# A change to a kernel

A Trainium2 kernel in raw Bass. Each change is traced through the code before it is run; then its result is given, and at the end why.

## The inputs

From the reference program:

~~~python
D_MODEL = 1024
BATCH = 1
SEQ = 512
DEPTH = 1
DEC_BATCH = 8
DEC_SEQ = 1
PAST_LEN = 256
PAGE_SIZE = 128
SSD_EXPAND = 2
D_INNER = SSD_EXPAND * D_MODEL
SSD_HEAD_DIM = 64
SSD_HEADS = D_INNER // SSD_HEAD_DIM
SSD_GROUPS = 4
SSD_HPG = SSD_HEADS // SSD_GROUPS
SSD_STATE = 128
SSD_CONV = 4
SSD_CONV_DIM = D_INNER + 2 * SSD_GROUPS * SSD_STATE
SSD_CHUNK = 128
NSA_HEADS = 16
NSA_KV_HEADS = 4
NSA_GQ = NSA_HEADS // NSA_KV_HEADS
NSA_HEAD_DIM = 64
CMP_LEN = 32
CMP_STRIDE = 16
CMP_RATIO = CMP_LEN // CMP_STRIDE
CMP_HIDDEN = 2 * NSA_HEAD_DIM
SEL_BLOCK = 64
SEL_TOPN = 16
SEL_FORCE = 1.0e4
WINDOW = 512
QUERY_BLOCK = 128
MEM_TOKENS = 256
MEM_HEADS = 4
MEM_HEAD_DIM = 256
D_FF = 2816
FFN_CONV = 3
ROPE_THETA = 10000.0
EPS = 1e-6
N_BRANCH = 3
IN_SIZES = (D_INNER, SSD_CONV_DIM, SSD_HEADS, NSA_HEADS * NSA_HEAD_DIM,
            6 * NSA_KV_HEADS * NSA_HEAD_DIM, 3 * NSA_HEADS, MEM_HEADS * MEM_HEAD_DIM,
            N_BRANCH * D_MODEL)
D_IN_PROJ = sum(IN_SIZES)
~~~

The reference program's inputs, by name, type and shape:

~~~text
x_prompt: float32 [1, 512, 1024]
x_sample: float32 [8, 1, 1024]
cache_nsa_cmp_k: float32 [1, 20, 128, 4, 64]
cache_nsa_cmp_v: float32 [1, 20, 128, 4, 64]
cache_nsa_sel_k: float32 [1, 20, 128, 4, 64]
cache_nsa_sel_v: float32 [1, 20, 128, 4, 64]
state_nsa_win_k: float32 [1, 8, 256, 4, 64]
state_nsa_win_v: float32 [1, 8, 256, 4, 64]
state_ssd_conv: float32 [1, 8, 3, 3072]
state_ssd: float32 [1, 8, 32, 64, 128]
cache_mem_k: float32 [1, 8, 256, 4, 256]
cache_mem_v: float32 [1, 8, 256, 4, 256]
state_ffn_conv: float32 [1, 8, 2, 5632]
page_table: int32 [8, 2]
mem_prompt: float32 [1, 256, 1024]
norm_mix: float32 [1, 1024]
w_in: float32 [1, 1024, 11856]
b_merge: float32 [1, 3, 1024]
ssd_conv_w: float32 [1, 4, 3072]
ssd_conv_b: float32 [1, 3072]
ssd_dt_bias: float32 [1, 32]
ssd_a_log: float32 [1, 32]
ssd_d: float32 [1, 32]
ssd_norm: float32 [1, 2048]
w_ssd_o: float32 [1, 2048, 1024]
nsa_q_norm: float32 [1, 64]
nsa_k_norm: float32 [1, 3, 64]
cmp_k_pe: float32 [1, 32, 64]
cmp_k_w1: float32 [1, 2048, 128]
cmp_k_w2: float32 [1, 128, 64]
cmp_v_pe: float32 [1, 32, 64]
cmp_v_w1: float32 [1, 2048, 128]
cmp_v_w2: float32 [1, 128, 64]
w_nsa_o: float32 [1, 1024, 1024]
mem_norm: float32 [1, 1024]
w_mem_kv: float32 [1, 1024, 2048]
mem_q_norm: float32 [1, 256]
mem_k_norm: float32 [1, 256]
w_mem_o: float32 [1, 1024, 1024]
w_out: float32 [1, 1024, 1024]
norm_ffn: float32 [1, 1024]
w_up: float32 [1, 1024, 5632]
ffn_conv_w: float32 [1, 3, 5632]
ffn_conv_b: float32 [1, 5632]
w_down: float32 [1, 2816, 1024]
~~~

## The kernel

This version passes the check below. Parts that the changes do not touch are left out, as marked.

~~~python
from contextlib import ExitStack
import numpy as np
import concourse.bass as bass
from concourse import mybir
F32 = mybir.dt.float32
F32R = mybir.dt.float32r
BF16 = mybir.dt.bfloat16
I32 = mybir.dt.int32
ACT = mybir.ActivationFunctionType
ALU = mybir.AluOpType
AX_X = mybir.AxisListType.X
P = 128
D_MODEL = 1024
SEQ = 512
DEC = 8
COLS = SEQ + DEC
PAST = 256
PAGE = 128
PAGES = PAST // PAGE
KC = D_MODEL // P
TT = SEQ // P
D_INNER = 2048
DI = D_INNER // P
SSD_HEADS = 32
GROUPS = 4
HPG = SSD_HEADS // GROUPS
# ... lines 27 to 29 left out
XBC = (D_INNER + 2 * GROUPS * STATE) // P
HEADS = 16
KV = 4
GQ = HEADS // KV
HD = 64
CMP_LEN = 32
CMP_STRIDE = 16
NCP = SEQ // CMP_STRIDE - 1
NCS = PAST // CMP_STRIDE - 1
MEM = 256
MEM_HEADS = 4
D_FF = 2816
FC = D_FF // P
FCONV = 3
# ... lines 44 to 46 left out
ROWS = DEC * HEADS
PROMPT = slice(0, SEQ)
SAMPLE = slice(SEQ, COLS)
class Order:
    def __init__(self, eng, sem):
        self.eng, self.sem, self.base, self.n = eng, sem, 0, 0
# ... lines 53 to 63 left out
class Stage:
    taken = []
    def __init__(self, nc, ctx):
        self.nc, self.ctx = nc, ctx
    def sb(self, name, shape, dt=F32):
        return self.ctx.enter_context(self.nc.sbuf_tensor(name, shape, dt))
    def here(self):
        return -(-self.nc.sbuf_base // 32) * 32
    def over(self, name, shape, dt, offset):
        return self.nc.alloc_sbuf_tensor_at(name, shape, dt, offset=offset)
    def ps(self, name, shape):
        return self.ctx.enter_context(self.nc.psum_tensor(name, shape, F32))
    def sem(self, name):
        sem = self.nc.alloc_semaphore(name)
        Stage.taken.append(sem)
        return sem
    @staticmethod
    def hold(semaphores):
        for sem in semaphores:
            Stage.taken.remove(sem)
    @staticmethod
    def retire_semaphores(nc):
        nc.clear_and_free_semaphores(Stage.taken)
        Stage.taken.clear()
        nc.all_engine_barrier()
# ... lines 89 to 96 left out
class SplitWeights:
    def __init__(self, s, name, w_dram, raw=None, rings_of=None):
        self.w, self.kin, self.tiles = w_dram, w_dram.shape[2], w_dram.shape[0]
# ... lines 100 to 109 left out
        self.begun = False
# ... lines 111 to 121 left out
        self.begun = True
# ... lines 123 to 136 left out
        self.begun = True
        self.load(sp)
        self.begun = False
# ... lines 140 to 167 left out
    def write_ahead(self, act, i, u, last):
        for b in range(u * self.per, (u + 1) * self.per):
# ... lines 170 to 175 stand in the diff
    def write_low_of(self, pool, i, u):
        pool.wait_ge(self.high, i * 2 + (u + 1))
        pool.tensor_tensor(self.ring[:, u, 1], self.raw[:, u], self.ring[:, u, 0].bitcast(F32),
                           ALU.subtract).then_inc(self.low, 1)
# ... lines 180 to 190 left out
    def multiply_pair(self, pe, out, x, parts, ready):
        for k in range(KC):
            pe.wait_ge(ready, k + 1)
# ... lines 194 to 235 left out
def norm_columns(nc, name, src, src_dram, dst, gain, ones, eps, chunks, parts, width, following):
    with ExitStack() as ctx:
# ... lines 238 to 283 left out
        def _(dve):
# ... lines 285 to 289 left out
            for k in range(chunks):
# ... lines 291 to 294 left out
                if k:
# ... lines 296 to 302 stand in the diff
    turns = (2 + DI + XBC) // 2
    assert Z_FIRST + 2 * rounds == DI and lead + SIX * rounds == 2 * turns
    with ExitStack() as ctx:
        s = Stage(nc, ctx)
# ... lines 307 to 309 left out
        pp = s.ps("ssd_pp", [P, 2, 2, 512])
# ... lines 311 to 317 stand in the diff
        x_landed = [s.sem(f"nx_landed{n}") for n in range(PIECES)]
        first_landed, rest_landed = s.sem("consts_first"), s.sem("consts_rest")
        squared, summed, logged, scaled, normed, high, low = (s.sem("nx_" + v) for v in (
            "squared", "summed", "logged", "scaled", "normed", "high", "low"))
        state_landed, evacuated, convolved = s.sem("ssd_state_landed"), s.sem("ssd_evacuated"), s.sem("ssd_convolved")
        dve_order, stored, silu_done = s.sem("ssd_dve"), s.sem("ssd_stored"), s.sem("ssd_silu_done")
        block = ctx.enter_context(nc.Block())
        @block.sync
        def _(sp):
            sp.dma_start(tiles_of_c[0][:], d["consts_first"]).then_inc(first_landed, 16)
# ... lines 328 to 332 left out
            steps.load(sp)
            sp.dma_start(conv_s[:], d["ssd_state_conv"]).then_inc(state_landed, 16)
# ... lines 335 to 347 stand in the diff
                with pe.Fori(first, stop) as i:
# ... lines 349 to 358 left out
            pe.wait_ge(rest_landed, 16)
# ... lines 360 to 365 left out
        def _(act):
            act.dma_start(tiles_of_c[1][:], d["consts_rest"]).then_inc(rest_landed, 16)
# ... lines 368 to 384 left out
            act.wait_ge(rest_landed, 16)
# ... lines 386 to 430 left out
        def _(dve):
# ... lines 432 to 449 left out
            dve.wait_ge(rest_landed, 16)
# ... lines 451 to 454 left out
            def convolve(t, b, q):
# ... lines 456 to 469 left out
                dve.tensor_copy(at(tails, t), pad[:, b, SEQ:SEQ + CONV - 1]).then_inc(convolved, 1)
# ... lines 471 to 476 left out
                o.leave(rounds)
# ... lines 478 to 483 stand in the diff
        self.d, self.c, self.dt_raw, self.dxs = d, c, dt_raw, dxs
        self.ec, self.wend, self.cdec, self.log_dt_cum, self.dtr = ec, wend, cdec, log_dt_cum, dtr
# ... lines 486 to 496 left out
        self.dve_order, self.act_order, self.pe_order, self.ready, self.exped, self.expand_landed, self.rows_stored = (
            s.sem("dt_" + n) for n in ("dve", "act", "pe", "ready", "exped", "expand_landed", "rows_stored"))
# ... lines 499 to 501 left out
    def dve_all(self, dve):
        H = SSD_HEADS
        c, dt_raw, dxs, both, dtar, dts, dta = self.c, self.dt_raw, self.dxs, self.both, self.dtar, self.dts, self.dta
        t, ab, e, sq, p, a, cum, dend = (self.t, self.ab, self.e, self.sq, self.p, self.a, self.cum, self.dend)
        wend, log_dt_cum, dtr, cumt = self.wend, self.log_dt_cum, self.dtr, self.cumt
        act_order, pe_order, ready, exped = self.act_order, self.pe_order, self.ready, self.exped
# ... lines 508 to 538 left out
        dve.tensor_copy(cumt[:], pct[0:H, :]).then_inc(ready, 1)
        dve.wait_ge(exped, 1)
# ... lines 541 to 549 left out
    def act_c(self, act):
        act.wait_ge(self.ready, 1)
        act.activation(self.both[:, 1, :], self.dta[:, SAMPLE], ACT.Exp).then_inc(self.act_order, 1)
    def act_d(self, act):
        act.wait_ge(self.ready, 3)
# ... lines 555 to 557 left out
        act.activation(self.log_dt_cum[:], self.log_dt_cum[:], ACT.Ln).then_inc(self.exped, 1)
        act.dma_start(self.d["cum_rows"].rearrange("k (h i) -> h k i", h=SSD_HEADS),
                      self.cumt[:].rearrange("h (k i) -> h k i", k=TT)).then_inc(self.rows_stored, 16)
    def pe_rows(self, pe):
        H = SSD_HEADS
        pe.wait_ge(self.ready, 1)
# ... lines 564 to 567 left out
    def pe_sums(self, pe):
        tri, ones = self.c["tri"], self.c["ones"]
        pe.wait_ge(self.ready, 2)
        rows = self.dtar[:]
# ... lines 572 to 578 left out
        pe.wait_ge(self.expand_landed, 16)
        for k in range(DI):
# ... lines 581 to 587 stand in the diff
    G2 = GROUPS // 2
    STEPS = GROUPS * TT
    AHEAD = 4
    OUT = 2
    PAIRS = HC // OUT
# ... lines 593 to 599 stand in the diff
        y = s.over("sc_y", [P, HPG, HEAD_P], F32, y_at)
        yx = s.sb("sc_yx", [P, 2, XC, P])
        state = s.sb("sc_state", [P, GROUPS, W])
# ... lines 603 to 609 stand in the diff
        pcb = s.ps("sc_pcb", [P, 4, P])
        px = s.ps("sc_px", [P, HPG, HEAD_P])
        pyd = s.ps("sc_pyd", [P, HPG, HEAD_P])
        pyo = s.ps("sc_pyo", [P, HPG, HEAD_P])
        pst = s.ps("sc_pst", [P, HPG, HEAD_P])
# ... lines 615 to 622 stand in the diff
            "turned", "weighed_d", "gained", "gated", "dve"))
# ... lines 624 to 632 stand in the diff
        def of_state(name, v):
            g, k, _ = where(v)
            h0 = (k % 2) * HC
            return d[name][g * 2 + k // 2, :, h0:h0 + HC, :]
        @block.sync
# ... lines 638 to 647 stand in the diff
                    sp.wait_ge(mixed_up, v + 1)
                    load_rows(v + AHEAD)
                if v + AHEAD == STEPS:
                    sp.wait_ge(conv_stored, 32)
# ... lines 652 to 654 left out
                sp.dma_start(of_state("out_s_ssd", v), ring[:, v % TT]).then_inc(stored[v % TT], 16)
                if v + TT < STEPS:
                    sp.wait_ge(stored[v % TT], 16 * (v // TT + 1))
                    sp.dma_start(ring[:, v % TT], of_state("ssd_state", v + TT)).then_inc(landed[v % TT], 16)
            sp.wait_ge(state_done, STEPS)
            sp.dma_start(d["out_p_ssd"], state[:]).then_inc(prompt_stored, 16)
            for k in range(TT):
                sp.wait_ge(stored[k], 16 * GROUPS)
            sp.wait_ge(prompt_stored, 16)
        @block.gpsimd
# ... lines 665 to 671 stand in the diff
                col = SEQ + g * 2 + k // 2
                for n in range(2):
                    first = DI + n * GROUPS + (k % 2) * G2
                    ins = pool.tensor_tensor(diag[:, v % 2, n], c["ident"][:].unsqueeze(1).broadcast_to([P, G2, P]),
                                             xbct[:, first:first + G2, col:col + 1].broadcast_to([P, G2, P]), ALU.mult)
                ins.then_inc(diag_ready, 1)
            def gate(v):
                g, k, pos = where(v)
# ... lines 680 to 682 left out
            def scale(v):
                g, k, _ = where(v)
                pool.wait_ge(carried, v + 1)
                if k:
                    pool.wait_ge(state_done, v)
                    st = state[:, g].rearrange("p (a b) -> p a b", a=HPG)
                    pool.tensor_tensor(st, st, cdec[:, k, g * HPG:(g + 1) * HPG].unsqueeze(2).broadcast_to(
                        [P, HPG, HEAD_P]), ALU.mult).then_inc(scaled, 1)
            def mix(v):
                pool.wait_ge(taken, v + 1)
# ... lines 693 to 703 stand in the diff
                if v:
                    gate(v - 1)
# ... lines 706 to 713 stand in the diff
                if v + 2 < STEPS:
                    hide_future(v + 2)
                    pool.wait_ge(on_rows, v + 1)
                    diagonals(v + 2)
            gate(STEPS - 1)
        @block.tensor
        def _(pe):
            def front(v):
                g, k, pos = where(v)
                b, cc = xbct[:, DI + g, pos], xbct[:, DI + GROUPS + g, pos]
                if v:
                    pe.wait_ge(ready, v)
# ... lines 726 to 730 left out
                mm.then_inc(fronted, 1)
# ... lines 732 to 745 left out
            for v in range(STEPS):
                g, k, pos = where(v)
# ... lines 748 to 752 left out
                pe.wait_ge(ready, v + 1)
# ... lines 754 to 761 left out
                pe.wait_ge(mixed_up, v + 1)
# ... lines 763 to 769 left out
        def _(act):
            act.preload_act_table(ACT.Exp)
            def times_d(v):
                g, k, pos = where(v)
                if v >= 2:
                    act.wait_ge(gated, v - 1)
                for j in range(XC):
                    ins = act.activation(yx[:, v % 2, j, :], xbct[:, g * XC + j, pos], ACT.Copy,
                                         scale=c["ssd_d"][:, g * XC + j:g * XC + j + 1])
                ins.then_inc(weighed_d, 1)
            def decays(v):
# ... lines 781 to 787 stand in the diff
                g, k, _ = where(v)
                act.wait_ge(fronted, v + 1)
                if v >= 2:
                    act.wait_ge(multiplied, v - 1)
                act.copy(br[:, v % 2], pcb[:, 0:2, :])
                act.copy(xt[:, v % 2], px[:]).then_inc(taken, 1)
            def outers(v):
                g, k, _ = where(v)
                act.wait_ge(on_rows, v + 1)
                for n in range(HC):
                    q = v * PAIRS + n // OUT
                    if n % OUT == 0 and q >= 2:
                        act.wait_ge(stepped, q - 1)
                    ch = (k % 2) * HC + n
                    ins = act.activation(xb[:, q % 2, n % OUT, :], pbs[:, 0, n // (HC // G2)], ACT.Copy,
                                         scale=xdt_s[:, ch, g * 2 + k // 2:g * 2 + k // 2 + 1])
# ... lines 804 to 812 stand in the diff
                    decays(v + 1)
                times_d(v)
                if v + 1 < STEPS:
# ... lines 816 to 822 stand in the diff
            o = Order(dve, dve_order)
            def of_heads(t, v):
                g, k, _ = where(v)
                return t[:, k, g * HPG:(g + 1) * HPG].unsqueeze(2).broadcast_to([P, HPG, HEAD_P])
            def weigh(v):
                dve.wait_ge(taken, v + 1)
                dve.tensor_tensor(xend[:, v % 2], px[:], of_heads(wend, v), ALU.mult).then_inc(ready, 1)
# ... lines 830 to 853 left out
            def add_dx(v):
                dve.wait_ge(turned, v + 1)
                dve.wait_ge(weighed_d, v + 1)
                dve.tensor_tensor(yx[:, v % 2], yx[:, v % 2], pt, ALU.add).then_inc(gained, 1)
            def take_in(v):
# ... lines 859 to 861 left out
                if k:
                    o(dve.tensor_tensor(y[:], pyo[:], of_heads(ec, v), ALU.mult))
                    o.settle()
                    dve.tensor_tensor(y[:], y[:], pyd[:], ALU.add).then_inc(y_done, 1)
                    dve.wait_ge(scaled, g * (TT - 1) + k)
                    dve.tensor_tensor(st, st, pst[:], ALU.add).then_inc(state_done, 1)
                else:
# ... lines 869 to 879 stand in the diff
                    add_dx(v - 1)
                    read_state(v)
                    if v + 1 < STEPS:
# ... lines 883 to 897 stand in the diff
        sq = s.sb("ms_sq", [P, 2, COLS])
# ... lines 899 to 904 left out
        gained, high, low, gated, evacuated, weighed = (s.sem("ms_" + x) for x in (
            "gained", "src_high", "src_low", "gated", "evacuated", "weighed"))
        w.begun = True
        block = ctx.enter_context(nc.Block())
        @block.sync
        def _(sp):
            w.load(sp)
            for b in range(2):
                sp.wait_ge(w.low, w.total - 1 + b)
                following.load_piece(sp, 0, b)
# ... lines 915 to 922 stand in the diff
                if t >= 2:
                    pe.wait_ge(gated, t - 1)
                w.multiply(pe, t // 2, t % 2, lambda m: pg[:, t % 2, m, 0:HALF], h, 0, HALF_PARTS)
            pe.wait_ge(summed, DI)
# ... lines 927 to 930 left out
            pe.wait_ge(low, DI)
# ... lines 932 to 938 left out
        def _(act):
            act.preload_act_table(ACT.Sigmoid)
            def square(k):
                if k >= 3:
                    act.wait_ge(summed, k - 1)
                act.activation(sq[:, k % 2, :] if k else acc[:], zt[:, k, :], ACT.Square).then_inc(squared, 1)
            def take_high(k):
# ... lines 946 to 952 stand in the diff
                w.write_ahead(act, t // 2, t % 2, False)
                w.finished(act, t // 2, t % 2)
                act.activation(halves(mixed[:, t, :]), pg[:, t % 2, :, 0:HALF], ACT.Sigmoid,
                               bias=c["b_merge"][:, t:t + 1]).then_inc(gated, 1)
            take_high(DI - 1)
# ... lines 958 to 968 left out
        def _(dve):
            dve.memset(r[0:1, 0:1], 0.0).then_inc(evacuated, 2)
            dve.memset(r[0:1, 1:2], 0.0).then_inc(summed, 1)
            def take_low(k):
                dve.wait_ge(high, k + 1)
                dve.tensor_tensor(split[:, 1, k, :], zt[:, k, :], split[:, 0, k, :].bitcast(F32), ALU.subtract).then_inc(
                    low, 1)
            for k in range(DI):
                dve.wait_ge(squared, k + 1)
                dve.tensor_scalar(zt[:, k, :], zt[:, k, :], c["ssd_norm"][:, k:k + 1], None, ALU.mult).then_inc(gained, 1)
                if k:
                    dve.wait_ge(summed, k)
                    dve.tensor_tensor(acc[:], acc[:], sq[:, k % 2, :], ALU.add).then_inc(summed, 1)
# ... lines 982 to 994 left out
NR = NQ + KV
CK, CV, SV = NR, NR + 2, NR + 4
CMP_P = KV * NCP
CMP_S = KV * DEC * NCS
QK_SCALE = HD ** -0.5
class CompressedPages:
    def __init__(self, s, d):
        self.d = d
        self.rows = s.sb("cp_rows", [P, 2, DEC * PAGES, KV, CMP_STRIDE // 2, PAGE // CMP_STRIDE])
# ... lines 1004 to 1008 left out
    def load(self, sp, n):
# ... lines 1010 to 1012 left out
        page = sp.value_load(self.table[0:1, n:n + 1], min_val=0, max_val=pools[0].shape[0] - 1)
# ... lines 1014 to 1020 stand in the diff
        r = s.sb("nq_r", [P, COLS])
        n = s.sb("nq_n", [P, 2, COLS])
        t2 = s.sb("nq_t2", [P, COLS])
        assert nc.sbuf_base <= end, (nc.sbuf_base, end)
# ... lines 1025 to 1027 left out
        evacuated, stored, squared, summed, logged, scaled, normed, turned = (s.sem("nq_" + x) for x in (
# ... lines 1029 to 1032 left out
        def turns(eng, turn):
# ... lines 1034 to 1037 left out
            with eng.Fori(NR // 2 + 1, w.tiles // 2 - 1) as i:
                turn(i, (), (), False)
            turn(w.tiles // 2 - 1, (), (), True)
# ... lines 1041 to 1046 stand in the diff
                if t - 2 < DEC * PAGES:
                    pages.load(sp, t - 2)
            sp.wait_ge(rotated, NR)
            sp.dma_start(d["out_k"], qk[:, NQ:NR, :]).then_inc(stored, 16)
# ... lines 1051 to 1073 left out
        def _(act):
# ... lines 1075 to 1077 left out
            def turn(i, norm, rotate, last):
                for u in range(2):
                    t = i * 2 + u
                    if u in norm:
                        act.wait_ge(evacuated, t + 2)
                        act.activation(sq[:], at(qk, t - 1), ACT.Square).then_inc(squared, 1)
                    w.write_ahead(act, i, u, last)
                    if u in norm:
# ... lines 1086 to 1088 left out
                        act.activation(halves(r[:]), pss[:, :, 0:HALF], ACT.Ln, scale=1.0 / HD,
                                       bias=c["eps"][:, 0:1]).then_inc(logged, 1)
# ... lines 1091 to 1099 stand in the diff
            dve.wait_ge(tables_landed, 16 * len(tables))
# ... lines 1101 to 1107 left out
            def rotate_tile(t, u):
                dve.wait_ge(normed, t + 1)
                dve.tensor_tensor(at(qk, t), n[:, u, :], c["cos"][:], ALU.mult).then_inc(times_cos, 1)
# ... lines 1111 to 1113 left out
                dve.tensor_tensor(at(qk, t), at(qk, t), t2[:], ALU.add).then_inc(rotated, 1)
# ... lines 1115 to 1126 left out
            for dst, first, stop in ((qk, NR // 2 + 1, SV // 2), (vt, SV // 2, w.tiles // 2)):
                with dve.Fori(first, stop) as i:
# ... lines 1129 to 1135 stand in the diff
    CHUNKS = PAST // CMP_STRIDE
# ... lines 1137 to 1139 left out
    with ExitStack() as ctx:
        s = Stage(nc, ctx)
# ... lines 1142 to 1148 stand in the diff
        n = s.sb("cm_n", [P, NP_ALL])
# ... lines 1150 to 1155 left out
        pa = s.ps("cm_pa", [P, 2, 512])
# ... lines 1157 to 1163 stand in the diff
        rows_done, rows_out, gates_done, gates_out, gates_laid = (s.sem("tr_" + x) for x in (
            "rows_done", "rows_out", "gates_done", "gates_out", "stored"))
        block = ctx.enter_context(nc.Block())
        parts = ((0, CMP_P), (CMP_P, NP_ALL))
        rows = [(slice(i * P, (i + 1) * P), P) for i in range(TT)] + [(SAMPLE, DEC)]
        def lanes(kind):
            return flat[:, kind, 0:LANES * STEP].rearrange("p (l x) -> p l x", l=LANES)
        def lay_rows(eng, kind, par):
            for kv in range(KV):
                src = qk[(kv % 2) * HD:(kv % 2 + 1) * HD, CK + 2 * kind + kv // 2, PROMPT].rearrange(
                    "p (n l two) -> p l n two", l=LANES, two=2)[:, :, :, par]
                ins = eng.tensor_copy(lanes(kind)[par * HD:(par + 1) * HD, :, kv * 32:(kv + 1) * 32], src)
# ... lines 1176 to 1185 stand in the diff
        def _(pool):
            pool.memset(flat[:, :, LANES * STEP:], 0.0).then_inc(turned[0], 1)
# ... lines 1188 to 1190 left out
        def _(pe):
# ... lines 1192 to 1200 left out
            for kind in range(2):
                pe.wait_ge(w_landed[kind], 16)
# ... lines 1203 to 1212 left out
                pe.wait_ge(pages.landed[kind], 16 * DEC * PAGES)
# ... lines 1214 to 1218 left out
            pe.wait_ge(w2_landed, 16)
            pe.wait_ge(hidden, 2)
            pe.wait_ge(rows_out, 1 + len(rows))
# ... lines 1222 to 1313 left out
def attend_prompt(nc, d, c, qk, vr, gates, kct, vcp, ot, kt_sel, vt, v_landed, following):
    PAIRS = KV // 2
    JOBS = [None] + [(i, (b,)) for i in (3, 2) for b in range(2)] + [(i, (0, 1)) for i in (1, 0)]
# ... lines 1317 to 1320 left out
    with ExitStack() as ctx:
# ... lines 1322 to 1334 left out
        copied, scored, shifted, exped = (s.sem("ap_" + x) for x in ("copied", "scored", "shifted", "exped"))
# ... lines 1336 to 1497 left out
        def _(dve):
# ... lines 1499 to 1551 left out
            def evacuate(g, ch, j, first=False):
# ... lines 1553 to 1556 left out
                rows, w = (slice(0, NCP), SEQ) if j == 0 else (slice(0, P), len(JOBS[j][1]) * width(j))
# ... lines 1558 to 1600 left out
        def _(act):
# ... lines 1602 to 1617 left out
            def evacuate(g, ch, j, first=False):
# ... lines 1619 to 1622 left out
                rows, w = (slice(0, NCP), SEQ) if j == 0 else (slice(0, P), len(JOBS[j][1]) * width(j))
# ... lines 1624 to 1641 left out
def merge_nsa(nc, d, c, w, qk, vr, gates_s, kct, vcs, ot, split, kt, vt, v_landed, h, mixed, mem, squares, mem_split,
# ... lines 1643 to 1647 left out
    with ExitStack() as ctx:
# ... lines 1649 to 1681 left out
        scored, shifted, exped, weighted, turned, taken, valued, summed, o_done, o_turned, dve_steps = (
            s.sem("as_" + x) for x in ("scored", "shifted", "exped", "weighted", "turned", "taken", "valued", "summed",
                                       "o_done", "o_turned", "dve"))
        gated, opened, multiplied, evacuated, high, low, o_placed = (s.sem("mn_" + x) for x in (
            "gated", "opened", "multiplied", "evacuated", "src_high", "src_low", "o_placed"))
# ... lines 1687 to 1691 left out
        def _(sp):
# ... lines 1693 to 1697 left out
            def values(n):
                part = slice(n * DEC // 2, (n + 1) * DEC // 2)
                sp.dma_start(vt[:, part], d["win_v"][:, part]).then_inc(vw_landed, 16)
# ... lines 1701 to 1719 left out
            for b in range(2):
                sp.wait_ge(w.low, w.total - 1 + b)
                following.load_piece(sp, 0, b)
        @block.gpsimd
        def _(pool):
# ... lines 1725 to 1732 stand in the diff
            def gates(t):
# ... lines 1734 to 1753 left out
            def values(b):
                pe.wait_ge(taken, b + 1)
# ... lines 1756 to 1765 left out
            pe.matmul(pcs[:, 0:CMP_S], q64, kct[0:HD, CMP_P:], start=True, stop=True).then_inc(cmp_scored, 1)
# ... lines 1767 to 1879 left out
        def _(dve):
            steps = Order(dve, dve_steps)
# ... lines 1882 to 1892 left out
            def weigh(b):
                dve.wait_ge(exped, b + 1)
                do(dve.reciprocal(st[:, 3:4], st[:, 2:3]))
                do(dve.tensor_tensor(st[:, 3:4], st[:, 3:4], gates_s[:, 1 + b:2 + b], ALU.mult))
                do(dve.tensor_scalar(wt, wt, st[:, 3:4], None, ALU.mult))
                dve.tensor_scalar(wn[:], c["own_seq"][:], wt[:, PAST:PAST + 1], None, ALU.mult).then_inc(weighted, 1)
# ... lines 1899 to 1975 left out
        following.begun = True
def project_mem(nc, d, c, h, mem, mk, mvt, mv, qm, w, ring, landed, following, spare):
    KB = MEM // P
    TILES = 3 * MC
    HEADS_K, JOBS = MEM_HEADS, 2 * MEM_HEADS
    FIRST_V = 2 * MC
    with ExitStack() as ctx:
# ... lines 1983 to 1989 left out
        evacuated, squared, gathered, summed, logged, scaled, normed = (s.sem("mp_" + x) for x in (
            "evacuated", "squared", "gathered", "summed", "logged", "scaled", "normed"))
        rows_done, rows_out, stored = s.sem("mp_rows"), s.sem("mp_rows_out"), s.sem("mp_stored")
# ... lines 1993 to 2009 left out
        def _(sp):
# ... lines 2011 to 2015 left out
            for q in range(MC + SLOTS, TILES):
# ... lines 2017 to 2019 left out
                if u == SLOTS:
                    sp.wait_ge(normed, HEADS_K)
                    sp.dma_start(d["out_mem_k"], mk).then_inc(stored, 16)
                piece(q)
            for b in range(2):
                sp.wait_ge(w.low, w.total - 1 + b)
                following.load_piece(sp, 0, b)
            sp.wait_ge(evacuated, TILES)
            sp.dma_start(d["out_mem_v"], mvt).then_inc(stored, 16)
# ... lines 2029 to 2036 stand in the diff
                pe.wait_ge(evacuated, FIRST_V + t + 1)
# ... lines 2038 to 2061 left out
        def _(act):
# ... lines 2063 to 2084 left out
            following.write_first_after(act, w)
        @block.vector
        def _(dve):
# ... lines 2088 to 2093 stand in the diff
                n, width = len(parts), parts[0].stop
                dve.tensor_copy(dst[:, at_q, :].rearrange("p (a n) -> p a n", a=n), pp[:, q % 2, 0:n, 0:width]).then_inc(
                    evacuated, 1)
                if q + 2 < TILES:
                    w.write_low_of(dve, (q + 2) // 2, q % 2)
# ... lines 2099 to 2107 left out
                if j is not None:
# ... lines 2109 to 2112 left out
                    dve.tensor_tensor(both[:, 0:width], sq[:, 0, 0:width], sq[:, 1, 0:width], ALU.add).then_inc(gathered, 1)
# ... lines 2114 to 2117 left out
        following.begun = True
def memory_branch(nc, d, c, h, om, both, mk, mv, qm, mixed, mixed_split, w, ring, landed, following, gate, spare):
    KB = MEM // P
    QUERIES = 2 * P
    JOBS = MEM_HEADS * TT // 2
    BEFORE = KC - 2
    with ExitStack() as ctx:
# ... lines 2125 to 2143 left out
        scored, shifted, exped, weighted, turned, taken, summed, written, dve_order = (s.sem("mb_" + x) for x in (
# ... lines 2145 to 2148 left out
        gated, opened, src_high, src_low, evacuated, mixed_high, mixed_low = (s.sem("mb_" + x) for x in (
            "gated", "opened", "src_high", "src_low", "evacuated", "mixed_high", "mixed_low"))
        block = ctx.enter_context(nc.Block())
        @block.gpsimd
        def _(pool):
            pool.memset(zeros, 0.0).then_inc(zeroed, 1)
# ... lines 2155 to 2162 stand in the diff
                sp.wait_ge(w.low, q - 1)
                w.load_piece(sp, q // 2, q % 2)
# ... lines 2165 to 2179 left out
        def _(pe):
            ident = c["ident"]
            def gates(t):
# ... lines 2183 to 2185 left out
            def scores(j):
                hd, i0 = j // 2, 2 * (j % 2)
                if j >= 2:
                    pe.wait_ge(exped, j - 1)
# ... lines 2190 to 2194 left out
            def turn_weights(j):
                pe.wait_ge(weighted, j + 1)
                if j:
                    pe.wait_ge(taken, j)
# ... lines 2199 to 2213 left out
            def sample(n):
                q, rows, dst = n % DEC, qd if n < DEC else wd, sample_scores if n < DEC else sample_values
# ... lines 2216 to 2330 left out
        def _(dve):
# ... lines 2332 to 2340 left out
            def weigh(j):
                u = j % 2
                dve.wait_ge(exped, j + 1)
                o(dve.reciprocal(den[:, u], den[:, u]))
                o.settle()
                dve.tensor_tensor(wj[:, u], wj[:, u], den[:, u].unsqueeze(2).broadcast_to([P, 2, MEM]),
                                  ALU.mult).then_inc(weighted, 1)
# ... lines 2348 to 2396 left out
        following.begun = True
def finish_layer(nc, d, c, h, x, split, act_t, w_out, w_up, w_down, spare, end):
    with ExitStack() as ctx:
# ... lines 2400 to 2408 left out
        tails = s.sb("up_tails", [P, FC, 2, FCONV - 1])
        conv_s = s.sb("up_conv_s", [P, FC, 2, DEC * FCONV])
# ... lines 2411 to 2418 left out
        evacuated, convolved, silued, dve_order, state_landed, stored, made, out_high, out_low = (
# ... lines 2420 to 2662 left out
NSA_CONSTANTS = {
# ... lines 2664 to 2674 left out
def build_layer(nc, d):
    both = (PROMPT, SAMPLE)
    Stage.taken.clear()
    with ExitStack() as whole:
        top = Stage(nc, whole)
        c, tiles_of_c = {}, []
# ... lines 2681 to 2684 left out
        mixed, gates_raw = top.sb("mixed", [P, KC, COLS]), top.sb("gates_raw", [3 * HEADS, COLS])
        chunk = 4 * KC * P
        ring_at = (nc.sbuf_usable_end - 6 * chunk) // 32 * 32
        shared = Ring(top.over("mm_raw", [P, 2, KC, P], F32, ring_at + 4 * chunk),
                     top.over("mm_ring", [P, 2, 2, KC, P], F32R, ring_at))
        with ExitStack() as ctx:
            s = Stage(nc, ctx)
            w_ssd_merge, w_qk = (SplitWeights(s, n, d[x], rings_of=shared) for n, x in (("ms", "w_ssd_merge"), ("nq", "w_qk")))
            zt, r = s.sb("zt", [P, DI, COLS]), s.sb("zr", [P, COLS])
            with ExitStack() as inner:
                s = Stage(nc, inner)
                xbct = s.sb("xbct", [P, XBC, COLS])
# ... lines 2697 to 2702 stand in the diff
                    "ec", "wend", "cdec", "log_dt_cum", "dtr"))
                dxs = s.sb("dxs", [P, DI, 2, DEC])
                with ExitStack() as rings:
# ... lines 2706 to 2713 stand in the diff
            ot = s.sb("ot", [P, KC, COLS])
            with ExitStack() as inner:
                s = Stage(nc, inner)
                nsa = {n: s.sb("c_" + n, shape) for n, shape in NSA_CONSTANTS.items()}
                qk_at = s.here()
                qk = s.sb("qk", [P, SV, COLS])
                vr = s.sb("vr", [P, TT + 1, 2 * KV * HD])
                gates, gates_s = s.sb("gates", [P, TT, 3 * HEADS]), s.sb("gates_s", [ROWS, 3])
                kct, vcp, vcs = s.sb("kct", [P, CMP_P + CMP_S]), s.sb("vcp", [P, KV, HD]), s.sb("vcs", [P, KV, HD])
                c.update(nsa)
# ... lines 2724 to 2731 stand in the diff
                kt_sel = s.sb("kt_sel", [P, 2, DEC, PAST + 1])
                vt_at = s.here()
                vt, v_landed = s.sb("as_vt", [P, DEC, PAGES, KV * HD]), s.sem("as_v_landed")
# ... lines 2735 to 2744 left out
            with ExitStack() as branch:
# ... lines 2746 to 2756 left out
                spare = s.sb("mem_spare", [P, 2 * KC * MEM])
# ... lines 2758 to 2769 left out
def tiles(w):
# ... lines 2771 to 2785 left out
def constants():
    f = np.float32
    i = np.arange(P)
    pos = np.concatenate([np.arange(SEQ), np.full(DEC, PAST)]).astype(f)
# ... lines 2790 to 2800 left out
    end = np.arange(NCP) * CMP_STRIDE + CMP_LEN - 1
# ... lines 2802 to 2855 left out
        "w_qk": tiles(np.concatenate([wq, sk, wk, ck, cv, sv, wv], axis=1)),
# ... lines 2857 to 2915 left out
def build_program(nc, arrays):
# ... lines 2917 to 2921 left out
    d["cum_rows"] = nc.dram_tensor("cum_rows", [TT, SSD_HEADS * P], F32, kind="Internal").ap()
# ... lines 2923 to 2931 left out
~~~

## The check

Each version is built for the chip and then run in the instruction-level simulator with its race detector on. The run must end, and the outputs must be finite and agree with the reference within bounds. A version can fail by a data race, a semaphore race, a deadlock, NaN or inf, wrong values, a read of memory that it has not written, or a refusal by the build. The simulator fills memory that was never written with NaN and refuses most reads of bytes that still belong to an earlier tile.

## Change 1, to the kernel above

~~~diff
--- before.py
+++ after.py
@@ -170,6 +170,8 @@
             if not last or b + 2 < 2 * self.per:
                 self.write_high(act, i, b + 2)
     def write_low(self, pool):
+        if self.begun:
+            self.write_low_of(pool, 0, 1)
         with pool.Fori(1 if self.begun else 0, self.total // 2) as i:
             for u in range(2):
                 self.write_low_of(pool, i, u)
@@ -296,7 +298,7 @@
                     split(k - 1)
             split(chunks - 1)
         following.begin(block)
-def project_ssd(nc, d, c, tiles_of_c, h, zt, xbct, tails, conv_s, dt_raw, gates_raw, w, results, scratch, end):
+def project_ssd(nc, d, c, tiles_of_c, h, zt, xbct, tails, conv_s, dt_raw, gates_raw, w, results, scratch, seg, rows_landed, masked):
     Z_FIRST, X_FIRST, SIX = 6, 4, 6
     rounds = (XBC - X_FIRST) // 4
     lead = 2 + Z_FIRST + X_FIRST
@@ -311,7 +313,6 @@
         total = s.ps("nx_total", [P, 2, 512])
         x, sq, n2 = xbct[:, 0:KC, :], acc, pad[:, :, CONV - 1:]
         r = s.sb("nx_r", [P, COLS])
-        assert nc.sbuf_base <= end, (nc.sbuf_base, end)
         PIECES = 4
         QUARTER = KC // PIECES
         steps = StepSizes(s, d, c, dt_raw, *results, scratch, total[0:2 * SSD_HEADS, 0, :], total[:, 1, :])
@@ -335,13 +336,22 @@
             w.begun = True
             w.load(sp)
             w.begun = False
+            sp.wait_ge(steps.rows_stored, 16)
+            for v in range(FIRST_ROWS):
+                sp.dma_start(seg[:, TT // 2 + v].rearrange("p a b -> p (a b)"),
+                             d["cum_rows"][v:v + 1, 0:HPG * P].broadcast_to([P, HPG * P])).then_inc(rows_landed[v], 16)
             sp.wait_ge(convolved, 2 + XBC)
             sp.dma_start(d["out_p_conv"], tails[:]).then_inc(stored, 16)
             sp.dma_start(d["out_s_conv"], conv_s[:]).then_inc(stored, 16)
-            sp.wait_ge(steps.rows_stored, 16)
         @block.gpsimd
         def _(pool):
             w.write_low(pool)
+            pool.wait_ge(rest_landed, 16)
+            for v in range(FIRST_ROWS):
+                at_v = seg[:, TT // 2 + v]
+                pool.wait_ge(rows_landed[v], 16)
+                pool.tensor_tensor(at_v, at_v, c["ssd_mask"][:].unsqueeze(1).broadcast_to([P, HPG, P]),
+                                   ALU.add).then_inc(masked, 1)
         @block.tensor
         def _(pe):
             def some(first, stop):
@@ -478,6 +488,7 @@
     return stored
 LOG1P_TERMS = 7
 TINY = 2.0e-38
+FIRST_ROWS = 2
 class StepSizes:
     def __init__(self, s, d, c, dt_raw, ec, wend, cdec, log_dt_cum, dtr, dxs, scratch, pct, pex):
         H = SSD_HEADS
@@ -581,7 +592,7 @@
             mm = pe.matmul(self.pex[:, k * 2 * DEC:(k + 1) * 2 * DEC], self.expand[:, k * P:(k + 1) * P],
                            self.both[:].rearrange("p a b -> p (a b)"), start=True, stop=True)
         mm.then_inc(self.pe_order, 1)
-def scan(nc, d, c, xbct, zt, dxs, ec, wend, cdec, log_dt_cum, scratch, y_at, ring_at, following, conv_stored):
+def scan(nc, d, c, xbct, zt, dxs, ec, wend, cdec, log_dt_cum, scratch, y_at, seg, ring_at, following, conv_stored, rows_landed, masked, spare):
     W = HPG * HEAD_P
     XC = W // P
     HC = DI // 2
@@ -593,7 +604,6 @@
     with ExitStack() as ctx:
         s = Stage(nc, ctx)
         br = s.sb("sc_br", [P, 2, 2, P])
-        seg = s.over("sc_seg", [P, AHEAD, HPG, P], F32, ring_at)
         m = s.sb("sc_m", [P, 2, HPG, P])
         xt = s.sb("sc_xt", [P, 2, HPG, HEAD_P])
         xend = s.sb("sc_xend", [P, 2, HPG, HEAD_P])
@@ -603,7 +613,7 @@
         diag = s.sb("sc_diag", [P, 2, 2, G2, STATE])
         hc = s.sb("sc_hc", [P, HC, STATE])
         xdt_s = s.sb("sc_xdt_s", [P, DI, DEC])
-        y_s = s.sb("sc_y_s", [P, DEC, DI])
+        y_s, xd = s.sb("sc_y_s", [P, DEC, DI]), spare[:, 0:DI * DEC].rearrange("p (k s) -> p k s", k=DI)
         assert nc.sbuf_base <= ring_at, (nc.sbuf_base, ring_at)
         ring = scratch[:].rearrange("p a b -> p (a b)")[:, 0:TT * HC * STATE].rearrange(
             "p (u k n) -> p u k n", u=TT, k=HC)
@@ -615,8 +625,8 @@
         pbs = s.ps("sc_pbs", [P, 2, G2, STATE])
         xb = s.ps("sc_xb", [P, 2, 4, STATE])
         pt = pyd[:].rearrange("p a b -> p (a b)").rearrange("p (j n) -> p j n", j=XC)
-        masked, exped, fronted, taken, ready, mixed_up = (s.sem("sc_" + x) for x in (
-            "masked", "exped", "fronted", "taken", "ready", "mixed_up"))
+        exped, fronted, taken, ready, mixed_up = (s.sem("sc_" + x) for x in (
+            "exped", "fronted", "taken", "ready", "mixed_up"))
         carried, multiplied, scaled, y_done, state_done = (s.sem("sc_" + x) for x in (
             "carried", "multiplied", "scaled", "y_done", "state_done"))
         turned, weighed_d, gained, gated, dve_order = (s.sem("sc_" + x) for x in (
@@ -624,9 +634,10 @@
         diag_ready, on_rows, outer, stepped, read_out = (s.sem("sc_" + x) for x in (
             "diag_ready", "on_rows", "outer", "stepped", "read_out"))
         landed, stored = [s.sem(f"sc_landed{u}") for u in range(TT)], [s.sem(f"sc_stored{u}") for u in range(TT)]
-        rows_landed = [s.sem(f"sc_rows_landed{u}") for u in range(AHEAD)]
         sample_x, prompt_stored = s.sem("sc_sample_x"), s.sem("sc_prompt_stored")
         block = ctx.enter_context(nc.Block())
+        def slot_of(v):
+            return (v + AHEAD // 2) % AHEAD
         def where(v):
             g, k = divmod(v, TT)
             return g, k, slice(k * P, (k + 1) * P)
@@ -638,10 +649,11 @@
         def _(sp):
             def load_rows(v):
                 g, k, _ = where(v)
-                sp.dma_start(seg[:, v % AHEAD].rearrange("p a b -> p (a b)"),
+                sp.dma_start(seg[:, slot_of(v)].rearrange("p a b -> p (a b)"),
                              d["cum_rows"][k:k + 1, g * HPG * P:(g + 1) * HPG * P].broadcast_to([P, HPG * P])).then_inc(rows_landed[v % AHEAD], 16)
             for v in range(TT):
-                load_rows(v)
+                if v >= FIRST_ROWS:
+                    load_rows(v)
                 sp.dma_start(ring[:, v], of_state("ssd_state", v)).then_inc(landed[v], 16)
             for v in range(STEPS):
                 if v + AHEAD < STEPS:
@@ -665,7 +677,7 @@
         def _(pool):
             def hide_future(v):
                 pool.wait_ge(rows_landed[v % AHEAD], 16 * (v // AHEAD + 1))
-                pool.tensor_tensor(seg[:, v % AHEAD], seg[:, v % AHEAD],
+                pool.tensor_tensor(seg[:, slot_of(v)], seg[:, slot_of(v)],
                                    c["ssd_mask"][:].unsqueeze(1).broadcast_to([P, HPG, P]), ALU.add).then_inc(masked, 1)
             def diagonals(v):
                 g, k, _ = where(v)
@@ -693,11 +705,9 @@
                 pool.wait_ge(exped, v + 1)
                 if v >= 2:
                     pool.wait_ge(multiplied, v - 1)
-                pool.tensor_tensor(m[:, v % 2], seg[:, v % AHEAD], br[:, v % 2, 0, :].unsqueeze(1).broadcast_to(
+                pool.tensor_tensor(m[:, v % 2], seg[:, slot_of(v)], br[:, v % 2, 0, :].unsqueeze(1).broadcast_to(
                     [P, HPG, P]), ALU.mult).then_inc(mixed_up, 1)
             diagonals(0)
-            hide_future(0)
-            hide_future(1)
             diagonals(1)
             mix(0)
             for v in range(STEPS):
@@ -706,8 +716,6 @@
                 scale(v)
                 if v + 1 < STEPS:
                     mix(v + 1)
-                else:
-                    following.write_low_of(pool, 0, 1)
                 if v + 2 == STEPS:
                     pool.wait_ge(mixed_up, STEPS)
                     following.write_low_of(pool, 0, 0)
@@ -781,7 +789,7 @@
                 g, k, _ = where(v)
                 act.wait_ge(masked, v + 1)
                 for e in range(HPG):
-                    at_e = seg[:, v % AHEAD, e, :]
+                    at_e = seg[:, slot_of(v), e, :]
                     ins = act.activation(at_e, at_e, ACT.Exp, bias=log_dt_cum[:, k, g * HPG + e:g * HPG + e + 1])
                 ins.then_inc(exped, 1)
             def take_front(v):
@@ -804,9 +812,9 @@
                     if n % OUT == OUT - 1:
                         ins.then_inc(outer, 1)
             act.wait_ge(sample_x, 1)
-            outers(0)
             take_front(0)
             decays(0)
+            outers(0)
             for v in range(STEPS):
                 if v + 1 < STEPS:
                     take_front(v + 1)
@@ -816,7 +824,7 @@
                     outers(v + 1)
                 if v + 2 >= STEPS:
                     b = v + 2 - STEPS
-                    act.wait_ge(mixed_up, STEPS - AHEAD + 2 * b + 1)
+                    act.wait_ge(mixed_up, (STEPS - 1, STEPS - AHEAD + 1)[b])
                     following.write_high(act, 0, b)
         @block.vector
         def _(dve):
@@ -869,11 +877,13 @@
                     dve.tensor_copy(y[:], pyd[:]).then_inc(y_done, 1)
                     dve.tensor_copy(st, pst[:]).then_inc(state_done, 1)
             dve.tensor_tensor(xdt_s[:], xbct[:, 0:DI, SAMPLE], dxs[:, :, 0, :], ALU.mult).then_inc(sample_x, 1)
+            dve.tensor_tensor(xd[:], xbct[:, 0:DI, SAMPLE],
+                              c["ssd_d"][:].unsqueeze(2).broadcast_to([P, DI, DEC]), ALU.mult).then_inc(sample_x, 1)
             for v in range(STEPS):
                 if v == 0:
+                    weigh(0)
                     step(0)
                     read_state(0)
-                    weigh(0)
                     weigh(1)
                 else:
                     step(v)
@@ -883,15 +893,15 @@
                         weigh(v + 1)
                 take_in(v)
             add_dx(STEPS - 1)
-            dve.tensor_tensor(xdt_s[:], xbct[:, 0:DI, SAMPLE],
-                              c["ssd_d"][:].unsqueeze(2).broadcast_to([P, DI, DEC]), ALU.mult).then_inc(sample_x, 1)
             dve.wait_ge(sample_x, 2)
-            dve.tensor_tensor(xdt_s[:], xdt_s[:], y_s[:].rearrange("p s k -> p k s"), ALU.add).then_inc(sample_x, 1)
+            dve.tensor_tensor(xd[:], xd[:], y_s[:].rearrange("p s k -> p k s"), ALU.add).then_inc(sample_x, 1)
             dve.wait_ge(sample_x, 3)
-            dve.tensor_tensor(zt[:, :, SAMPLE], zt[:, :, SAMPLE], xdt_s[:], ALU.mult)
+            dve.tensor_tensor(zt[:, :, SAMPLE], zt[:, :, SAMPLE], xd[:], ALU.mult)
 def merge_ssd(nc, d, c, zt, r, h, mixed, w, following):
     GATES = KC // 2
     PER = DI // KC
+    SHARES = (3, 2, 3, 2, 3, 2, 1, 0)
+    assert len(SHARES) == KC and sum(SHARES) == DI
     with ExitStack() as ctx:
         s = Stage(nc, ctx)
         split = s.sb("ms_split", [P, 2, DI, COLS], F32R)
@@ -915,8 +925,7 @@
         @block.gpsimd
         def _(pool):
             w.write_low(pool)
-            for b in range(2):
-                following.write_low_of(pool, 0, b)
+            following.write_low_of(pool, 0, 0)
         @block.tensor
         def _(pe):
             for t in range(KC):
@@ -946,7 +955,7 @@
                 act.wait_ge(gained, k + 1)
                 act.copy(split[:, 0, k, :], zt[:, k, :]).then_inc(high, 1)
             for t in range(KC):
-                for k in (2 * t, 2 * t + 1):
+                for k in range(sum(SHARES[:t]), sum(SHARES[:t + 1])):
                     square(k)
                     if k:
                         take_high(k - 1)
@@ -1014,7 +1023,7 @@
         for kind, pool in enumerate(pools):
             sp.dma_start(self.rows[:, kind, n], pool[bass.ds(page, 1)].rearrange("a p k l n -> (a p) k l n")
                          ).then_inc(self.landed[kind], 16)
-def project_nsa(nc, d, c, h, qk, vt, tables, pages, w, end):
+def project_nsa(nc, d, c, h, qk, vt, tables, pages, w, end, pos, laid):
     with ExitStack() as ctx:
         s = Stage(nc, ctx)
         sq = s.sb("nq_sq", [P, COLS])
@@ -1041,6 +1050,7 @@
         @block.sync
         def _(sp):
             pages.load_table(sp)
+            sp.dma_start(pos[:], d["cmp_pe"]).then_inc(laid, 16)
             for t in range(2, w.tiles):
                 sp.wait_ge(w.low, t - 1)
                 w.load_piece(sp, t // 2, t % 2)
@@ -1091,9 +1101,6 @@
                         act.wait_ge(logged, t)
                         act.activation(r[:], r[:], ACT.Exp, scale=-0.5).then_inc(scaled, 1)
             turns(act, turn)
-            act.wait_ge(evacuated, 2 + w.tiles)
-            act.dma_start(d["out_cmp"], qk[:, CK:CK + 4, :]).then_inc(stored, 16)
-            act.dma_start(d["out_v"], vt[:]).then_inc(stored, 16)
         @block.vector
         def _(dve):
             dve.memset(t2[0:1, 0:1], 0.0).then_inc(evacuated, 2)
@@ -1129,7 +1136,7 @@
                     for u in range(2):
                         evacuate(i, u, dst, (i - (first if dst is vt else 0)) * 2 + u)
     return stored
-def compress_rows(nc, d, c, qk, kct, vcp, vcs, vt, gates_raw, vr, gates, gates_s, pages, scratch, rows_stored):
+def compress_rows(nc, d, c, qk, kct, vcp, vcs, vt, gates_raw, vr, gates, gates_s, pages, scratch, rows_stored, pos, laid):
     LANES = CMP_STRIDE // 2
     STEP = KV * (SEQ // CMP_STRIDE) + 2
     ROW = LANES * STEP + SEQ // CMP_STRIDE
@@ -1142,7 +1149,6 @@
         flat = scratch[:].rearrange("p a b -> p (a b)")[:, 0:2 * ROW].rearrange("p (k n) -> p k n", k=2)
         w1 = s.sb("cm_w1", [P, 2, 2 * LANES, P])
         w2 = s.sb("cm_w2", [P, 2, 2 * HD])
-        pos = s.sb("cm_pos", [P, 2, 2 * LANES])
         pb = s.sb("cm_pb", [P, 2])
         hid = [s.sb("cm_hid" + x, [P, NP_ALL]) for x in "kv"]
         r = s.sb("cm_r", [P, NP_ALL])
@@ -1157,7 +1163,7 @@
         pv = s.ps("cm_pv", [P, 2, KV, HD])
         php = [x[:, 0:PW] for x in (php0, pv[:].rearrange("p a k n -> p (a k n)"))]
         pg = pv[:].rearrange("p a k n -> p (a k n)")[:, 0:(TT + 1) * G].rearrange("p (i g) -> p i g", g=G)
-        w_landed, w2_landed, laid = [s.sem(f"cm_w_landed{u}") for u in range(2)], s.sem("cm_w2_landed"), s.sem("cm_laid")
+        w_landed, w2_landed = [s.sem(f"cm_w_landed{u}") for u in range(2)], s.sem("cm_w2_landed")
         turned = [s.sem(f"cm_turned{u}") for u in range(2)]
         summed, moved, joined, hidden = (s.sem("cm_" + x) for x in ("summed", "moved", "joined", "hidden"))
         products, act_order, dve_order = s.sem("cm_products"), s.sem("cm_act"), s.sem("cm_dve")
@@ -1176,10 +1182,11 @@
             ins.then_inc(turned[par], 1)
         @block.sync
         def _(sp):
-            sp.dma_start(pos[:], d["cmp_pe"]).then_inc(laid, 16)
             for kind in range(2):
                 sp.dma_start(w1[:, kind], d["cmp_w1"][:, kind]).then_inc(w_landed[kind], 16)
             sp.dma_start(w2[:], d["cmp_w2"]).then_inc(w2_landed, 16)
+            sp.dma_start(d["out_cmp"], qk[:, CK:CK + 4, :]).then_inc(rows_stored, 16)
+            sp.dma_start(d["out_v"], vt[:]).then_inc(rows_stored, 16)
             sp.wait_ge(gates_laid, 32)
             sp.wait_ge(rows_stored, 48)
         @block.gpsimd
@@ -1725,8 +1732,7 @@
             pool.memset(pd[:], 0.0).then_inc(zeroed, 1)
             pool.memset(qd, 0.0).then_inc(zeroed, 1)
             w.write_low(pool)
-            for b in range(2):
-                following.write_low_of(pool, 0, b)
+            following.write_low_of(pool, 0, 0)
         @block.tensor
         def _(pe):
             ident = c["ident"]
@@ -2029,8 +2035,7 @@
             sp.wait_ge(stored, 32)
         @block.gpsimd
         def _(pool):
-            for b in range(2):
-                following.write_low_of(pool, 0, b)
+            following.write_low_of(pool, 0, 0)
         @block.tensor
         def _(pe):
             def rows(t):
@@ -2088,6 +2093,7 @@
             def take_rows(t):
                 dve.wait_ge(rows_done, t + 1)
                 dve.tensor_copy(mv[:, :, t * P:(t + 1) * P], pv[:, t % 2, 0:KB, :]).then_inc(rows_out, 1)
+            w.write_low_of(dve, 0, 1)
             for q in range(TILES):
                 _, dst, at_q, parts = shape(q)
                 dve.wait_ge(w.used, q + 1)
@@ -2155,8 +2161,7 @@
             pool.memset(qd, 0.0).then_inc(zeroed, 1)
             pool.memset(wd, 0.0).then_inc(zeroed, 1)
             w.write_low(pool)
-            for b in range(2):
-                following.write_low_of(pool, 0, b)
+            following.write_low_of(pool, 0, 0)
         @block.sync
         def _(sp):
             def piece(q):
@@ -2697,6 +2702,8 @@
                 raw_at = ring_at + 4 * chunk
                 tails = s.over("ssd_tails", [P, XBC, CONV - 1], F32, raw_at)
                 conv_s = s.over("ssd_conv_s", [P, XBC, DEC, CONV], F32, raw_at + chunk)
+                seg = s.over("sc_seg", [P, TT, HPG, P], F32, ring_at)
+                rows_landed, masked = [s.sem(f"sc_rows_landed{u}") for u in range(TT)], s.sem("sc_masked")
                 dt_at = s.here()
                 dt_raw = s.sb("dt_raw", [SSD_HEADS, COLS])
                 ec, wend, cdec, log_dt_cum, dtr = (s.sb("t_" + n, [P, TT, SSD_HEADS]) for n in (
@@ -2706,8 +2713,8 @@
                     w = SplitWeights(Stage(nc, rings), "ssd", d["w_ssd"], raw=raw_slots(mixed))
                     stored = project_ssd(nc, d, c, tiles_of_c, h, zt, xbct, tails, conv_s, dt_raw, gates_raw, w,
                                 (ec, wend, cdec, log_dt_cum, dtr, dxs),
-                                mixed[0:SSD_HEADS].rearrange("p a b -> p (a b)")[:, D_INNER:2 * D_INNER], raw_at)
-                scan(nc, d, c, xbct, zt, dxs, ec, wend, cdec, log_dt_cum, mixed, dt_at, ring_at, w_ssd_merge, stored)
+                                mixed[0:SSD_HEADS].rearrange("p a b -> p (a b)")[:, D_INNER:2 * D_INNER], seg, rows_landed, masked)
+                scan(nc, d, c, xbct, zt, dxs, ec, wend, cdec, log_dt_cum, mixed, dt_at, seg, ring_at, w_ssd_merge, stored, rows_landed, masked, r)
             merge_ssd(nc, d, c, zt, r, h, mixed, w_ssd_merge, w_qk)
         with ExitStack() as ctx:
             s = Stage(nc, ctx)
@@ -2724,8 +2731,9 @@
                 with ExitStack() as rows:
                     vt = Stage(nc, rows).sb("vt", [P, 4, COLS])
                     pages = CompressedPages(Stage(nc, rows), d)
-                    stored = project_nsa(nc, d, c, h, qk, vt, nsa, pages, w_qk, ring_at)
-                    compress_rows(nc, d, c, qk, kct, vcp, vcs, vt, gates_raw, vr, gates, gates_s, pages, ot, stored)
+                    pos, laid = Stage(nc, rows).sb("cm_pos", [P, 2, CMP_STRIDE]), s.sem("cm_laid")
+                    stored = project_nsa(nc, d, c, h, qk, vt, nsa, pages, w_qk, ring_at, pos, laid)
+                    compress_rows(nc, d, c, qk, kct, vcp, vcs, vt, gates_raw, vr, gates, gates_s, pages, ot, stored, pos, laid)
                 Stage.retire_semaphores(nc)
                 s = Stage(nc, inner)
                 kt_at = s.here()
~~~

### Trace

1. Hunks in order.
 - `write_low`: extra `write_low_of(pool, 0, 1)` when `begun`.
 - `project_ssd`: new arguments `seg, rows_landed, masked`; an assert on `sbuf_base` removed; two row loads and two mask adds added; the `rows_stored` wait moved up.
 - `scan`: `seg` passed in, `slot_of(v)` for `v % AHEAD`, first two loads and `hide_future` calls dropped, `xd` in `zr`, act and DVE openings reordered, `write_high` waits changed, `write_low_of(0, 1)` dropped.
 - `merge_ssd`: `SHARES`, one low dropped.
 - `project_nsa`/`compress_rows`: `pos`, `laid` and two output DMAs moved.
 - `merge_nsa`, `project_mem`, `memory_branch`: one low of `following` dropped; `project_mem` gets `w.write_low_of(dve, 0, 1)`.

2. Geometry of `seg`. It is [P, 4, 8, 128] F32, 16384 bytes at `ring_at`. `mm_ring` is [P, 2, 2, 8, 128], also 16384. A slot is 4096 bytes: slot 0 = u0 high, 1 = u0 low, 2 = u1 high, 3 = u1 low. `tails` starts at `ring_at + 4 * chunk`, just past it.

3. Slots by hand. `slot_of(v) = (v + 2) % 4`: v=0 gives 2, v=1 gives 3, v=2 gives 0, v=3 gives 1, v=15 gives 1. `project_ssd` fills `seg[:, TT // 2 + v]`, slots 2 and 3, from `cum_rows[v]`, head group 0; `of g=0, k=v` is the same row. `load_rows(v + AHEAD)` after `mixed_up >= v + 1` reuses the slot of v. Agreement.

4. Row semaphores. `rows_landed[0]` reaches 16 in `project_ssd` and 32 by v=4; `hide_future(4)` waits 16*(4//4+1)=32. `rows_landed[2]` gets its first 16 in `scan`, and `hide_future(2)` waits 16. `masked` is 2 at entry, so `decays(0)` and `decays(1)` pass, and `hide_future(2)` makes 3. No retirement stands between the two calls, and `return stored` follows `o.leave(rounds)` directly.

5. The DRAM read of `cum_rows`. Act writes it with `.then_inc(self.rows_stored, 16)`, and sync now does `sp.wait_ge(steps.rows_stored, 16)` before reading. The Trainium skill's page on DMA says only the full completion count orders a dependent DMA; 16 is that count. Sync has finished `w.load(sp)` by then, so no weight piece hangs behind the wait. The mask add waits `rest_landed` and `rows_landed[v]`; all operands are SBUF, legal on GpSimd.

6. Do the new rows land on a temporary of `project_ssd`? The removed assert limited the stack up to `nx_r` to `raw_at`; the new need is `ring_at + 8192`. `scan` asserts its own base: br 2048, m 8192, xt 4096, xend 4096, yx 4096, state 8192, diag 4096, hc 4096, two of 512, in all 39936 above the common base B, so B <= ring_at - 39936. `project_ssd` adds a weight ring of about 16384, leaving 31744 for its temporaries. `acc`, `pad` and `r` take perhaps 10 KiB; the `StepSizes` allocations are left out, so the sum cannot be formed. This stays a risk, not a finding.

7. Handing `mm_ring` to the merge weights. `write_high` b=0 goes to slot 0, last read by mix(14): wait 15 = STEPS - 1. b=1 goes to slot 2, last read by mix(12): wait 13 = STEPS - AHEAD + 1. Low of u0 goes to slot 1, last read by mix(15), and `pool.wait_ge(mixed_up, STEPS)` precedes it. Low of u1 goes to slot 3, written only in the next block. At v=14 act waits for mix(14), which pool issues at its v=13; mix(15) needs `decays(15)`, which act has issued already. No cycle.

8. Opening order of `scan`. Act: take_front(0) needs `fronted` 1, decays(0) needs `masked` 1, then outers(0) needs `on_rows` and `stepped`. DVE: weigh(0) waits `taken` 1, already ahead of outers(0), then step(0). front(1) waits `ready` 1, from weigh(0). The PE opening is partly left out; the printed waits close without a cycle.

9. `xd`: 16*8 = 128 floats of `zr`, which holds 520. `zr` is otherwise used by `merge_ssd`, in a later block. DVE writes `xdt_s` (1) then `xd` (2) on one queue; act's wait for 1 can only be met by the first. Does the early 2 lose an order for `y_s`? The add no longer waits on an instruction placed after `read_state(15)`. But `take_in(15)` has k=3 and runs `o(dve.tensor_tensor(y[:]...` with `o.settle()` after `read_state(15)` in the same FIFO engine, so that completion wait stands between. The final multiply waits for 3.

10. `write_low` chain. `merge_ssd` sets `w.begun = True`; low (0,0) comes from `scan` and makes 1, then pool issues (0,1), waiting `high` 2, and `Fori` starts at 1. Count 2 before piece 2, as before. In `project_nsa`, sync for t=2 waits `low` 1 and for t=3 waits 2, so raw slot 1 is not overwritten before (0,1) has read it. `project_mem` does it on DVE ahead of its q loop.

11. Is there a producer that still writes both lows? `attend_prompt` takes `following`, and `norm_columns` calls `following.begin(block)`; both bodies, and the method, are left out with no hunk. If either writes (0,1) and sets `begun` for a user of `write_low`, the piece would be written twice, against PE reads and the reload of raw. The printed `w.begun = True; w.load(sp); w.begun = False` shows that a handover of loads alone also exists. `finish_layer` must likewise supply low (0,1) of `w_out` itself, through `write_low` or directly. Printed lines do not decide either.

12. `SHARES` sums 3+2+3+2+3+2+1+0 = 16 = DI. t=0 does squares 0, 1, 2 and highs 0, 1; square(3) waits `summed` 2, met by the memset plus k=1. t=7 is empty; `take_high(DI - 1)` remains. DVE's printed waits are on increments of act and of DVE itself, though act's later squares come behind `w.finished`, which waits for PE.

13. Moved DMAs. `rows_stored` still totals 48: 16 from `out_k`, 32 now from sync in `compress_rows`, before `sp.wait_ge(rows_stored, 48)`. `pos` is [P, 2, 16], equal to 2 * LANES, 128 bytes, allocated in `rows` over both calls; `laid` counts 16 once.

14. Weighing. Every printed count and slot agrees. The riskiest new access is the row DMA into slots 2 and 3 during `project_ssd`, ordered by `sp.wait_ge(steps.rows_stored, 16)`, with space unproven; next is the unseen double low of step 11, which would appear as a data race. The forecast is a pass, with those two reservations.

Verdict before the run: it passes the check (chance of passing: 62 in 100).

### Result

The version passed the check. It also gave the right result on a Trainium2 chip.

## Why change 1 passed

A near version deadlocked:

~~~text
DeadlockException: Deadlock detected!
simulate(): machine quiescent with 45 timeline(s) still parked — deadlock:
  core 0 I-10618: parked on SemWait { wait: SyncWait { sync_type: semaphore, id: 109, ant_name: Some("mp_low"), wait_mode: sem_ge_imm, wait_value: Some(24), wait_reg: None }, receive_overhead_ns: 29 }
  core 0 I-10635:
~~~

From that version to this one:

~~~diff
--- before.py
+++ after.py
@@ -2094,4 +2094,5 @@
                 dve.wait_ge(rows_done, t + 1)
                 dve.tensor_copy(mv[:, :, t * P:(t + 1) * P], pv[:, t % 2, 0:KB, :]).then_inc(rows_out, 1)
+            w.write_low_of(dve, 0, 1)
             for q in range(TILES):
                 _, dst, at_q, parts = shape(q)
~~~

The easiest break is the handover of the first low halves. Predecessor pools now write only `following.write_low_of(pool, 0, 0)`; each successor must write piece (0, 1) itself. Most do so through the `begun` branch of `write_low`. `project_mem` never calls `write_low`: DVE writes its lows one by one, under `if q + 2 < TILES`, so it covers pieces 2 onward only. `w.write_low_of(dve, 0, 1)` before its q loop supplies the missing piece.

The count: the message's 24 agrees with `TILES = 3 * MC` if MC is 8 (its line is not printed). The predecessor, likely `merge_nsa`, gives 1, the new line 1, the loop 22: total 24. The near version lacks that line and reaches 23, so a wait for `mp_low` 24 never ends, as the message shows. Which instruction I-10618 is, the message does not say; sync's `sp.wait_ge(w.low, w.total - 1 + b)` at b = 1 asks for 24, and the last tile's multiply likely does too.

The deciding rule comes from the code: every piece must have its one increment of `low`. Before the change `project_mem` got both first lows from its predecessor's pool, as in the loop `for b in range(2)` that the diff removes from `merge_nsa`.

In `scan`, slots 2 and 3 hold the early rows, and `mixed_up` waits of 15, 13 and 16 guard the slots given back to weights.

The trace in hindsight. The forecast was right. Step 10 met the deciding line, but only noted that "`project_mem` does it on DVE ahead of its q loop"; it never added 1 + 1 + 22 = 24, the count whose loss deadlocked the near version.

Recounted: 39936 and 31744 bytes, the slots, the waits 15 and 13, the shares' 16 and the 48 of `rows_stored`.

Step 6 guessed the size of the `project_ssd` temporaries, and step 8 rested partly on a left-out PE opening; step 9 relied on the unprinted body of `read_state`. Step 11's double low was a guess about left-out bodies. The pass settles that no such fault was met, and that no harmful overlap of the layout was met; the chip run gave the right result too.

To carry over. When a change moves a producer's increment from one block to the next, total the increments per piece for every successor, especially one that does not use the shared helper, against its largest wait.
